# A change to a kernel

A Trainium2 kernel in raw Bass. Each change is traced through the code before it is run; then its result is given, and at the end why.

## The inputs

From the reference program:

~~~python
D_MODEL = 2048
BATCH = 1
SEQ = 256
DEPTH = 1
MIX_WIDTH = D_MODEL
CONV_WIDTH = MIX_WIDTH // 2
CONV_GROUPS = 8
CONV_K = 3
ATTN_WIDTH = MIX_WIDTH - CONV_WIDTH
N_DIFF_HEADS = 8
DIFF_DK = ATTN_WIDTH // N_DIFF_HEADS // 2
DIFF_DV = 2 * DIFF_DK
FFN_DIM = 5632
Q_BLOCK = 128
EPS = 1e-6
IN_COLS = 3 * CONV_WIDTH + 3 * ATTN_WIDTH
kernel_name = "hybrid_conv_diffattn_macaron_block"
_drawn_inputs = setup_inputs
def setup_inputs(seed: int = 0) -> dict:
    key = jax.random.key(seed)
    ks = jax.random.split(key, 20)
    f32 = jnp.float32
    def w(k, shape, fan_in):
        return jax.random.normal(k, shape, f32) * fan_in ** -0.5
    def gain(k, shape):
        return 1.0 + 0.05 * jax.random.normal(k, shape, f32)
    return {
        "x": jax.random.normal(ks[0], (BATCH, SEQ, D_MODEL), f32),
        "ffn1_norm": gain(ks[1], (DEPTH, D_MODEL)),
        "ffn1_w_gate": w(ks[2], (DEPTH, D_MODEL, FFN_DIM), D_MODEL),
        "ffn1_w_up": w(ks[3], (DEPTH, D_MODEL, FFN_DIM), D_MODEL),
        "ffn1_w_down": w(ks[4], (DEPTH, FFN_DIM, D_MODEL), FFN_DIM),
        "mix_norm": gain(ks[5], (DEPTH, D_MODEL)),
        "w_in": w(ks[6], (DEPTH, D_MODEL, IN_COLS), D_MODEL),
        "conv_w": w(ks[7], (DEPTH, CONV_K, CONV_WIDTH), CONV_K),
        "lambda_q1": 0.1 * jax.random.normal(ks[8], (DEPTH, DIFF_DK), f32),
        "lambda_k1": 0.1 * jax.random.normal(ks[9], (DEPTH, DIFF_DK), f32),
        "lambda_q2": 0.1 * jax.random.normal(ks[10], (DEPTH, DIFF_DK), f32),
        "lambda_k2": 0.1 * jax.random.normal(ks[11], (DEPTH, DIFF_DK), f32),
        "subln_w": gain(ks[12], (DEPTH, DIFF_DV)),
        "w_out": w(ks[13], (DEPTH, MIX_WIDTH, D_MODEL), MIX_WIDTH),
        "ffn2_norm": gain(ks[14], (DEPTH, D_MODEL)),
        "ffn2_w_gate": w(ks[15], (DEPTH, D_MODEL, FFN_DIM), D_MODEL),
        "ffn2_w_up": w(ks[16], (DEPTH, D_MODEL, FFN_DIM), D_MODEL),
        "ffn2_w_down": w(ks[17], (DEPTH, FFN_DIM, D_MODEL), FFN_DIM),
        "final_norm": gain(ks[18], (D_MODEL,)),
    }
def setup_inputs(seed=0):
    import zlib
    import numpy as np
    out = dict(_drawn_inputs(seed))
    spreads = {}
    factors = {'lambda_k1': 8.0, 'lambda_q2': 8.0, 'subln_w': 2.925, 'ffn2_norm': 3.661}
    for name, (base, spread) in spreads.items():
        noise = np.random.default_rng([zlib.crc32(name.encode()), seed]).standard_normal(out[name].shape)
        drawn = base * np.exp(spread * noise) if base else spread * noise
        out[name] = __import__('jax').numpy.asarray(drawn.astype(out[name].dtype))
    for name, factor in factors.items():
        out[name] = (out[name] * factor).astype(out[name].dtype)
    return out
~~~

## The kernel

This version passes the check below. Parts that the changes do not touch are left out, as marked.

~~~python
import concourse.bass as bass
from concourse import mybir
from contextlib import ExitStack
F32 = mybir.dt.float32
F32R = mybir.dt.float32r
I32 = mybir.dt.int32
ALU = mybir.AluOpType
ACT = mybir.ActivationFunctionType
P = 128
QUADS = 4
MOVED = 16 * QUADS * QUADS
D = 2048
# ... lines 13 to 25 left out
GROUPS = FFN // W
XG = D // W
# ... lines 28 to 41 left out
PAIRED = {Q: K, V: B}
# ... lines 43 to 46 left out
FIRST, LAST = GROUPS, GROUPS + 1
G, U, P1, P2, P3, P4, P5, P6, P7 = "G", "U", "P1", "P2", "P3", "P4", "P5", "P6", "P7"
CHAIN = (P1, P5, P3, P6, P7)
# ... lines 50 to 64 left out
    return ((ffn, c) in LATE_AFTER) + ((ffn, c) in MORE_AFTER)
# ... lines 66 to 71 left out
def forms_of(ffn, c):
    n, m = problems(ffn, c), problems(ffn, c + 1)
    out = []
    rest = [(c, p, q) for p in (P2, P4) for q in range(n)]
    chain = [(c + 1, p, q) for p in CHAIN for q in range(m)]
    after = LAST_AFTER if c == FIRST else CHAIN_AFTER.get((n, m), ())
    late = [(c, p, 0) for p in LATE] if (ffn, c) in LATE_AFTER else []
    more = [(c, p, 0) for p in MORE] if (ffn, c) in MORE_AFTER else []
    for kind, extra, after in ((G, rest + late, REST_AFTER.get(n, ()) + LATE_AFTER.get((ffn, c), ())),
                               (U, chain + more, after + MORE_AFTER.get((ffn, c), ()))):
        for k in range(plain_chunks(ffn, c)):
            out.append((c, kind, k))
# ... lines 84 to 92 left out
def mix_unit(u):
    if u in PAIRED:
        return (0, P1, 1, P5, 2, P3, 3, P6, 4, P7, P2, P4, 5)
# ... lines 96 to 100 left out
def skipped_chunks(u):
    return CD - len([k for k in mix_unit(u) if k not in CHAIN + (P2, P4)])
# ... lines 103 to 110 left out
def out_unit(g):
    if g == OUT_PAIR:
        return (0, P1, 1, P5, 2, P3, 3, P6, 4, P7, P2, 5, P4)
# ... lines 114 to 130 left out
BLOCK_FORMS |= {CH_MIX + f for f, (_, _, k) in enumerate(MIX_ORDER) if k in CHAIN + (P2, P4)}
BLOCK_FORMS |= {CH_OUT + f for f, (_, k) in enumerate(OUT_FORMS) if k in CHAIN + (P2, P4)}
# ... lines 133 to 135 left out
def snaps_before(ffn, c):
    return 4 * ((len(MIXED[0]) + MIX_PROBLEMS) * ffn + len([g for g in MIXED[ffn] if g < c]))
# ... lines 138 to 177 left out
def hybrid_block(nc, x_in, wg1, wu1, wd1, w_in, w_out, wg2, wu2, wd2, gf, columns, lambdas, out):
    ctx = ExitStack()
    with ctx:
# ... lines 181 to 251 left out
        x_kept = nc.dram_tensor("x_kept", [SEQ, D], F32).ap()
        gate = sb("gate", [P, TT, W])
# ... lines 254 to 304 left out
        def form_in(c, p, q):
            b11, b12, b22 = blocks(c)
            return {P1: b11, P5: b12, P3: b22, P6: b22, P7: b11, P2: b12, P4: b12}[p][q]
# ... lines 308 to 310 left out
        def out_form_in(p):
            b11, b12, b22 = mix_b11, part_s[K], part_s[V]
            return {P1: b11, P5: b12[:], P3: b22[:], P6: b22[:], P7: b11, P2: b12[:], P4: b12[:]}[p]
        def mix_form_in(p):
            return {P1: mix_b11, P5: mix_b12[:], P3: mix_b22[:], P6: mix_b22[:], P7: mix_b11, P2: mix_b12[:], P4: mix_b12[:]}[p]
# ... lines 316 to 343 left out
        snapped = sem("snapped")
# ... lines 345 to 350 left out
        upper_done = sem("upper_done")
        drained = [sem("drained_first"), sem("drained_second")]
# ... lines 353 to 357 left out
        hid_turned = sem("hid_turned")
        hid_moved = [sem("hid_moved_first"), sem("hid_moved_second")]
# ... lines 360 to 398 left out
        def _(sp):
# ... lines 400 to 405 left out
            def load_x(g, rows=x_in[0]):
                src = rows.rearrange("(t p) n -> p t n", p=P)[:, :, g * W:(g + 1) * W]
# ... lines 408 to 421 left out
            def feed_mix(j, u):
                for k in mix_unit(u):
                    if k in CHAIN + (P2, P4):
                        continue
# ... lines 426 to 428 left out
                    if u == K and k == 3:
                        sp.wait_ge(lo_ready, CH_MIX + MIX_AT[j, Q, P7] + 1)
# ... lines 431 to 444 left out
            def feed(ch, ffn, wg, wu, wd):
# ... lines 446 to 449 left out
                def block_free(c, p, q):
                    if c == FIRST:
                        sp.wait_ge(chunk_used, ch + AT[ffn, c - 1, P7, 1] + 1)
                        if p == P4:
                            sp.wait_ge(lo_ready, ch + AT[ffn, c - 1, P4, 1] + 1)
                    elif c == LAST:
                        sp.wait_ge(chunk_used, ch + AT[ffn, FIRST, G, 0])
                        if q == 0:
                            sp.wait_ge(lo_ready, ch + AT[ffn, FIRST, {P7: L7, P4: L4}[p], 0] + 1)
                    elif problems(ffn, c - 1) > q:
                        sp.wait_ge(lo_ready, ch + AT[ffn, c - 1, p, q] + 1)
                def load_b11(c):
                    for q in range(problems(ffn, c)):
                        block_free(c, P7, q)
# ... lines 464 to 473 left out
                def load_late_b11(c):
                    if c == FIRST:
                        sp.wait_ge(chunk_used, ch + AT[ffn, GROUPS - 1, U, 3] + 1)
                    else:
                        sp.wait_ge(lo_ready, ch + AT[ffn, LAST, P7, 0] + 1)
# ... lines 479 to 512 left out
                rows = x_kept if ffn else x_in[0]
# ... lines 514 to 521 left out
                for c in range(ROUNDS):
# ... lines 523 to 625 left out
                    if c + 1 < ROUNDS:
                        last = plain_chunks(ffn, c + 1) - 1
                        for k in range(last):
# ... lines 629 to 644 left out
                            if c + 1 == FIRST and k == 7:
                                sp.wait_ge(lo_ready, ch + AT[ffn, FIRST, P4, 0] + 1)
                                load_x(0, rows)
                                load_x(1, rows)
                            if c + 1 == LAST and k == 7:
                                sp.wait_ge(chunk_used, ch + AT[ffn, LAST, P7, 1] + 1)
                                load_x(2, rows)
                                load_x(3, rows)
# ... lines 653 to 657 left out
            def first_chunk(w):
                src = w[0].rearrange("(k p) n -> p k n", p=P)
                rows = x_in[0].rearrange("(t p) n -> p t n", p=P)
                h = W // 2
                sp.dma_start(x[:, :, 0:h], rows[:, :, 0:h]).then_inc(x_half, 16)
                sp.dma_start(raw[0][:, 0], src[:, 0, 0:W]).then_inc(half_loaded, 16)
                sp.dma_start(x[:, :, h:W], rows[:, :, h:W]).then_inc(x_loaded[0], 16)
                sp.dma_start(raw[0][:, 1], src[:, 1, 0:W]).then_inc(raw_loaded[0], 16)
            def project(base, w, order):
                b12, b22 = part_s[K], part_s[V]
                left, right = (w, OUT_PAIR * W), (w, (OUT_PAIR + 1) * W)
                for g, k in OUT_FORMS:
                    if k in CHAIN + (P2, P4):
                        continue
                    load(base + OUT_AT[g, k], w, order[out_skipped(g) + k], g * W)
                    if (g, k) == (OUT_PAIR - 1, 4):
                        sp.wait_ge(lo_ready, CH_MIX + MIX_AT[J - 1, V, P7] + 1)
# ... lines 675 to 702 left out
        def _(pe):
            def each_or_all(ends):
                return [(t,) for t in range(TT)] if ends else [tuple(range(TT))]
            def unit(f, second, hi, lo, tile, opens, ends, lower_ends=True):
                pe.wait_ge(hi_ready, f + 1)
                slot = f % RING
                for tiles in each_or_all(ends):
                    for t in tiles:
                        ts = slice(t * P, (t + 1) * P)
                        for kk in range(KC):
                            kt = KC * tile + kk
                            pe.matmul(bank[2 * second + t][:], hi[:, kt, ts], w_hi[slot][:, kk], start=(opens and kk == 0), stop=False)
                            pe.matmul(bank[2 * second + t][:], lo[:, kt, ts], w_hi[slot][:, kk], start=False, stop=False)
                    if 0 in tiles:
                        pe.wait_ge(lo_ready, f + 1)
                    for t in tiles:
                        ts = slice(t * P, (t + 1) * P)
                        for kk in range(KC):
                            mm = pe.matmul(bank[2 * second + t][:], hi[:, KC * tile + kk, ts], w_lo[slot][:, kk], start=False,
                                           stop=(ends and (t == 0 or lower_ends) and kk == KC - 1))
                    if ends and 0 in tiles:
                        mm.then_inc(upper_done, 1)
                mm.then_inc(chunk_used, 1)
            def chunk(f, ffn, c, second, k, opens, ends, rows=None):
                slot, first, on_sums = f % RING, 4 * (c % 2) + 2 * second, problems(ffn, c) > 0
                hi, lo = (xT_hi, xT_lo) if c < GROUPS else (hT_hi, hT_lo)
                pe.wait_ge(hi_ready, f + 1)
                for tiles in [rows] if rows else each_or_all(ends):
                    for t in tiles:
                        ts = slice(t * P, (t + 1) * P)
                        for kk in range(KC):
                            kt = KC * plain_chunk(ffn, c, k) + kk
                            pe.matmul(bank[first + t][:], hi[:, kt, ts], w_hi[slot][:, kk], start=(opens and kk == 0), stop=False,
                                      skip_group_check=on_sums)
                            pe.matmul(bank[first + t][:], lo[:, kt, ts], w_hi[slot][:, kk], start=False, stop=False,
                                      skip_group_check=on_sums)
                    if 0 in tiles:
                        pe.wait_ge(lo_ready, f + 1)
                    for t in tiles:
                        ts = slice(t * P, (t + 1) * P)
                        for kk in range(KC):
                            kt = KC * plain_chunk(ffn, c, k) + kk
                            mm = pe.matmul(bank[first + t][:], hi[:, kt, ts], w_lo[slot][:, kk], start=False,
                                           stop=(ends and kk == KC - 1), skip_group_check=on_sums)
                    if ends and 0 in tiles:
                        mm.then_inc(upper_done, 1)
                if TT - 1 in tiles:
                    mm.then_inc(chunk_used, 1)
            def product(f, to, hi, lo, opens=False, seen=False, on_sums=True):
# ... lines 752 to 754 left out
                for kk in range(KC):
                    pe.matmul(acc, hi[:, kk], w_hi[slot][:, kk], start=(opens and kk == 0), stop=False, skip_group_check=on_sums)
# ... lines 757 to 762 left out
            def drained_before(second, pair):
                if pair > 0:
                    pe.wait_ge(drained[second], pair * TT)
# ... lines 766 to 771 left out
            def block_product(ch, pr, ffn, c, p, q):
                f, mine, last = ch + AT[ffn, c, p, q], 4 * (c % 2), q == problems(ffn, c) - 1
                snaps = snaps_before(ffn, c)
# ... lines 775 to 778 left out
                if p == P1:
# ... lines 780 to 787 left out
                    product(f, mine + 3, a_hi[0][0], a_lo[0][0], opens=(q == 0), seen=last, on_sums=False)
                if p == P5:
                    pe.wait_ge(token_lo[q], token_use(ffn, c, q) + 1)
                    product(f, mine + 2, s_hi[1][1], s_lo[1][1], opens=(q == 0), seen=last, on_sums=False)
                if p == P3:
                    if q == 0:
                        pe.wait_ge(snapped, snaps + (1 if problems(ffn, c - 1) else 2))
                    product(f, mine + 2, s_hi[0][1], s_lo[0][1])
                if p == P6:
                    if q == 0:
                        pe.wait_ge(snapped, snaps + 2)
                    product(f, mine + 3, s_hi[0][0], s_lo[0][0], seen=last)
                if p == P7:
                    if q == 0:
                        pe.wait_ge(snapped, snaps + 3)
                    product(f, mine + 3, s_hi[1][0], s_lo[1][0], seen=last)
                if p == P2:
# ... lines 805 to 807 left out
            def late_product(ch, pr, ffn, c, p):
# ... lines 809 to 812 left out
                if p == L1:
                    drained_before(1, pr + c)
                    product(f, other + 3, a_hi[0][0], a_lo[0][0], opens=True, seen=True, on_sums=False)
                if p == L5:
# ... lines 817 to 820 left out
                    product(f, other + 2, s_hi[1][1], s_lo[1][1], opens=True, seen=True, on_sums=False)
# ... lines 822 to 833 left out
            def more_product(ch, pr, ffn, c, p):
# ... lines 835 to 838 left out
                if p == M1:
                    pe.wait_ge(late_added, added)
                    product(f, other + 3, a_hi[0][0], a_lo[0][0], opens=True, seen=True, on_sums=False)
                if p == M5:
                    pe.wait_ge(token_lo[0], late_token_use(ffn) + 2)
                    product(f, other + 2, s_hi[1][1], s_lo[1][1], opens=True, seen=True, on_sums=False)
# ... lines 845 to 879 left out
            def mix_product(j, u, p):
# ... lines 881 to 883 left out
                if p == P1:
                    pe.wait_ge(drained[1], (PR_MIX + 3 * j + u // 2) * TT)
                    product(f, 3, a_hi[0][0], a_lo[0][0], opens=True, seen=True, on_sums=False)
                if p == P5:
                    pe.wait_ge(token_lo[0], MIX_TOKENS + 1)
                    product(f, 2, s_hi[1][1], s_lo[1][1], opens=True, seen=True, on_sums=False)
                if p == P3:
                    pe.wait_ge(snapped, snaps + 2)
# ... lines 892 to 894 left out
                if p == P7:
                    pe.wait_ge(snapped, snaps + 3)
                    product(f, 3, s_hi[1][0], s_lo[1][0], seen=True)
                if p == P2:
# ... lines 899 to 908 left out
                    if kk == 0:
                        pe.wait_ge(turned_lo, TB_X1 + 1)
                    for t in range(TT):
                        pe.matmul(bank[t][:], xT_lo[:, kk, t * P:(t + 1) * P], w_hi[0][:, kk], start=False, stop=False)
                    pe.wait_ge(half_lo if kk == 0 else lo_ready, 1)
                    for t in range(TT):
                        mm = pe.matmul(bank[t][:], xT_hi[:, kk, t * P:(t + 1) * P], w_lo[0][:, kk], start=False, stop=False)
                mm.then_inc(chunk_used, 1)
            def banks_free(pair, second):
                if not (isinstance(pair, int) and pair == 0):
                    pe.wait_ge(drained[second], pair * TT)
            def turn(src, banks, t, done):
                for b in range(2):
                    for kk in range(2):
                        blk = 2 * b + kk
                        mm = pe.transpose(bank[banks[b]][:, kk * SEQ + t * P:kk * SEQ + (t + 1) * P],
                                          src[:, t, blk * P:(blk + 1) * P], ident[:])
                    if t == TT - 1:
                        mm.then_inc(done, 1)
            def turn_drained(tb, pair, second, src):
                pe.wait_ge(turned_lo, tb)
                for t in range(TT):
                    pe.wait_ge(drained[second], pair * TT + t + 1)
                    turn(src, T_HIGH, t, turned)
            def turn_half(b, g=0):
                banks = T_LOW if g % 2 == 0 else T_HIGH
                if g == 0:
                    pe.wait_ge(x_half if b == 0 else x_loaded[0], 16)
                for kk in range(2):
                    for t in range(TT):
                        mm = pe.transpose(bank[banks[b]][:, kk * SEQ + t * P:kk * SEQ + (t + 1) * P],
                                          x[:, t, g * W + (2 * b + kk) * P:g * W + (2 * b + kk + 1) * P], ident[:])
                mm.then_inc(turned, 1)
            def turn_x(g):
                if g >= 2:
                    pe.wait_ge(turned_lo, TB_X1 + 2 * (g - 1))
                pe.wait_ge(x_loaded[g], 16)
                for b in range(2):
                    turn_half(b, g)
            def feed_round(ch, pr, ffn, tbx, c, start=False, early=None):
                for g, kind, k in forms_of(ffn, c):
                    if kind in LATE:
                        late_product(ch, pr, ffn, g, kind)
                        continue
                    if kind in MORE:
                        more_product(ch, pr, ffn, g, kind)
                        continue
                    if kind not in (G, U):
                        block_product(ch, pr, ffn, g, kind, k)
                        continue
# ... lines 959 to 965 stand in the diff
                        pe.wait_ge(hid_lo, GROUPS * ffn + GROUPS - 1)
                    if c == FIRST and k == last:
                        pe.wait_ge(hid_lo, GROUPS * ffn + GROUPS)
                    if c == 0 and start and kind == G and k == 0:
                        first_unit()
                        turn_x(1)
                        continue
                    if c == 0 and kind == G:
                        pe.wait_ge(turned_lo, tbx + k + 1)
                    if ffn and c == LAST and second and k > last - RING + 1:
                        continue
                    if ffn and c == LAST and second and k == last - RING + 1:
                        for t in range(TT):
                            for kk in range(k, last + 1):
# ... lines 980 to 985 stand in the diff
                    if c == 0 and start and kind == G and k in (1, 3):
                        turn_x(2 + k // 2)
            def out_product(f, hi, lo, p):
                mine = 2 * (OUT_PAIR % 2)
                a_hi, a_lo = halves(hi[:, OUT_TILES:OUT_TILES + 2 * KC]), halves(lo[:, OUT_TILES:OUT_TILES + 2 * KC])
                s_hi, s_lo = halves(first_s_hi), halves(first_s_lo)
                if p == P1:
                    product(f, 5, a_hi[0][0], a_lo[0][0], opens=True, seen=True, on_sums=False)
                if p == P5:
                    pe.wait_ge(token_lo[0], OUT_TOKENS + 1)
                    product(f, 4, s_hi[1][1], s_lo[1][1], opens=True, seen=True, on_sums=False)
                if p == P3:
                    pe.wait_ge(out_added, 2)
                    product(f, 4, s_hi[0][1], s_lo[0][1], seen=True)
                if p == P6:
                    product(f, 5, s_hi[0][0], s_lo[0][0], seen=True)
                if p == P7:
                    pe.wait_ge(out_added, 3)
                    product(f, 5, s_hi[1][0], s_lo[1][0], seen=True)
                if p == P2:
                    product(f, mine, a_hi[0][1], a_lo[0][1])
                if p == P4:
                    product(f, mine + 1, a_hi[1][1], a_lo[1][1], seen=True, on_sums=False)
            def project(ch, pr, hi, lo, ready, order, early):
                for g, k in OUT_FORMS:
                    f = ch + OUT_AT[g, k]
                    if k in CHAIN + (P2, P4):
                        out_product(f, hi, lo, k)
                        continue
                    if k == 0:
                        banks_free(pr + g // 2, g % 2)
                    if g == 0:
                        ready(k)
                    unit(f, g % 2, hi, lo, order[out_skipped(g) + k], opens=(k == 0), ends=(k == CD - out_skipped(g) - 1),
                         lower_ends=(g != OUT_PAIR))
                    if k == 0 and g == 0:
                        early()
            def feed_forward(ch, pr, ffn, tbx, start, early=None):
                for c in range(ROUNDS):
                    feed_round(ch, pr, ffn, tbx, c, start=start, early=early if c == 0 else None)
            def scores(hb, h, j):
                if h == 0:
                    pe.wait_ge(part_moved, MOVED * (3 * j + 2))
                    pe.wait_ge(q_copied, j + 1)
                    pe.wait_ge(conv_copied, 2 * j)
                else:
                    pe.wait_ge(masked, hb + h)
                for c in range(2):
                    cs = slice(c * DK, (c + 1) * DK)
                    for t in range(TT):
# ... lines 1036 to 1071 left out
            for j, u, k in MIX_ORDER:
                pair, hb, tb = PR_MIX + 3 * j, HJ * j, TB_HEAD + HJ * j
                if k in CHAIN + (P2, P4):
                    mix_product(j, u, k)
                    continue
                if k == 0 and u in PAIRED.values():
                    pe.wait_ge(snapped, mix_snaps_before(j, u) + 4)
# ... lines 1079 to 1111 left out
        def _(act):
# ... lines 1113 to 1118 left out
            def high_product(f, ffn, c, p, q):
# ... lines 1120 to 1124 left out
                elif p == P2:
                    act.wait_ge(b12_loaded[q], 32 * (n + 1))
                else:
                    act.wait_ge(summed[q], SUMS * n + {P5: 1, P6: 2, P7: 3, P4: 4}[p])
                act.wait_ge(chunk_used, f - RING + 1)
                act.activation(w_hi[f % RING][:], form_in(c, p, q)[:], ACT.Copy).then_inc(hi_ready, 1)
            def snapshot(to, of, f, scale=1.0):
                act.wait_ge(chunk_used, f + 1)
                act.activation(to, bank[of][:], ACT.Copy, scale=scale).then_inc(snapped, 1)
# ... lines 1134 to 1145 left out
            def high_mix(f):
                j, u, p = MIX_ORDER[f] if f < MIX_FORMS else (J, Q, f - MIX_FORMS)
                if p not in CHAIN + (P2, P4):
# ... lines 1149 to 1155 left out
                elif p == P2:
                    act.wait_ge(b12_loaded[0], 32 * (n + 1))
                else:
                    act.wait_ge(summed[0], SUMS * n + {P5: 1, P6: 2, P7: 3, P4: 4}[p])
                act.wait_ge(chunk_used, CH_MIX + f - RING + 1)
                act.activation(w_hi[(CH_MIX + f) % RING][:], mix_form_in(p), ACT.Copy).then_inc(hi_ready, 1)
            def keep_part(j, u, p):
                second = PAIRED[u]
                of, to = {P1: (3, part_s[u][:, 0]), P5: (2, part_s[second][:, 1]),
                          P6: (3, part_s[second][:, 0]), P7: (3, part_s[u][:, 1])}[p]
# ... lines 1166 to 1168 left out
                snapshot(to, of, CH_MIX + MIX_AT[j, u, p], scale=rstd[:, {P1: 0, P6: 0, P5: 1, P7: 1}[p]:][:, 0:1])
# ... lines 1170 to 1187 left out
            def split_hidden(hid, c):
                act.wait_ge(hid_moved[hid // GROUPS], MOVED * (c + 1))
                act.activation(by_quads(hT_hi[:, bass.ds(BT * c, BT), :]), by_rows(turned_in), ACT.Copy).then_inc(hid_hi, 1)
# ... lines 1191 to 1223 left out
            def unit_done(ch_end, pair, second, t):
                if t == 0:
                    act.wait_ge(upper_done, pair * 2 + second + 1)
                else:
                    act.wait_ge(chunk_used, ch_end)
            def feed_round(ch, pr, ffn, norm, c, start=False, early=None):
# ... lines 1230 to 1234 left out
                def gated(t):
                    unit_done(ch + AT[ffn, c, G, plain_chunks(ffn, c) - 1] + 1, pr + c, 0, t)
                    act.activation(gate[:, t], bank[4 * (c % 2) + t][:], ACT.Silu, scale=rstd[:, t:t + 1]).then_inc(drained[0], 1)
                def free_before(second):
                    if pr + c > 0:
                        act.wait_ge(drained[second], (pr + c) * TT)
# ... lines 1241 to 1254 left out
                def open_gate_lower():
                    snapshot(bank[4 * (nx % 2) + 1][:], 4 * (nx % 2) + 3, done(P7))
                for i, (g, kind, k) in enumerate(ahead_of(ffn, c)):
                    at = g - c, kind, k
                    if start and i == 0:
                        split_first(2)
                    if kind in (G, U):
                        high(ch + AT[ffn, g, kind, k])
                    elif kind is None and ffn == 0:
                        high_mix(k)
                    elif kind in LATE + MORE:
                        high_late(ch + AT[ffn, g, kind, k], ffn, g, kind)
                    elif kind:
                        high_product(ch + AT[ffn, g, kind, k], ffn, g, kind, k)
# ... lines 1269 to 1274 left out
                    if c == 0:
                        if at == (1, P1, 0):
                            split_tokens(1, 0, token_use(ffn, 1, 0) + 1)
                        if at == (0, U, 2):
# ... lines 1279 to 1281 left out
                            gated(0)
                            gated(1)
# ... lines 1284 to 1289 left out
                        if at == ((1, P7, 1) if m == 2 else (0, U, 7)):
                            keep_up_upper()
                        if at == ((1, G, 0) if m == 2 else (1, P2, 0)):
                            open_gate_lower()
                        continue
                    if c == 1 and n == 1 and at == (0, U, 1):
                        split_tokens(1, 1, 2 * ffn + 1)
                    if c == GROUPS - 1 and at == (0, U, 1):
                        split_tokens(FIRST, 0, token_use(ffn, FIRST, 0) + 1)
                    if c == FIRST:
                        if at == (0, G, 12):
                            split_hidden(hid_of(ffn), GROUPS - 1)
                        if at == (0, G, 7):
                            split_tokens(LAST, 1, 2 * ffn + 2)
                        if at == (0, G, 16) and ffn:
                            act.activation(spare_out[:], spare[:], ACT.Sqrt)
                        if at == (0, U, 3):
                            squared(0)
                        if at == (1, P3, 1):
                            keep_up_lower()
                            open_gate_upper()
                        if at == (0, U, 16) and ffn == 0:
                            split_block(0, 0)
                        if at == (1, P7, 1):
                            keep_up_upper()
                        if at == (1, G, 0):
                            open_gate_lower()
                    elif c == LAST:
                        if at == (0, G, 3):
                            squared(1)
                        if at == (0, G, 6):
                            act.wait_ge(chunk_used, ch + AT[ffn, LAST, P7, 0] + 1)
                            split_tokens(LAST, 0, late_token_use(ffn) + 1)
                        if at == (0, G, 14) and ffn == 0:
                            act.wait_ge(lo_ready, ch + AT[ffn, LAST, L7, 0] + 1)
                            split_block(0, 1)
                        if at == (0, U, 12 if ffn else 3):
                            squared(2)
                        if at == (0, U, 1) and ffn:
                            act.wait_ge(chunk_used, ch + AT[ffn, LAST, L7, 0] + 1)
                            split_tokens(LAST, 0, late_token_use(ffn) + 2)
                        if at == (0, U, 8) and ffn == 0:
                            act.wait_ge(chunk_used, ch + AT[ffn, LAST, L7, 0] + 1)
                            split_tokens(LAST, 0, MIX_TOKENS + 1)
                        if at == (0, U, 14) and ffn == 0:
                            split_block(0, 2)
                        if at == (1, None, RING - 1):
                            squared(3)
                    elif n == 2 and m == 2:
                        if at == (1, P3, 1):
# ... lines 1340 to 1346 stand in the diff
                        if at == (1, G, 1):
                            gated(0)
                            open_gate_lower()
                        if at == (1, P2, 1):
# ... lines 1351 to 1362 stand in the diff
                        if at == (1, P2, 0):
                            gated(0)
                        if at == (1, G, 1):
                            gated(1)
                    elif m == 2:
                        if at == (1, P3, 1):
                            keep_up_lower()
                        if at == (0, U, 3):
                            split_hidden(hid_of(ffn), c - 1)
                        if at == (1, P6, 1):
                            open_gate_upper()
                        if at == (1, P7, 0):
                            keep_up_upper()
                        if at == (1, G, 0):
                            open_gate_lower()
                        if at == (1, P2, 0):
                            gated(0)
                        if at == (1, P2, 1):
                            gated(1)
                    elif m == 1:
                        if at == (0, U, 2):
                            split_hidden(hid_of(ffn), c - 1)
                        if at == (0, U, 3):
                            keep_up_lower()
                        if at == (1, P6, 0):
                            open_gate_upper()
                        if at == (0, U, 5):
                            keep_up_upper()
                        if at == (1, G, 0):
                            open_gate_lower()
                        if at == (1, P2, 0):
                            gated(0)
                        if at == (1, G, 1):
                            gated(1)
            def hid_of(ffn):
                return GROUPS * ffn
            def split_last(tb, r):
                act.wait_ge(gcol_ready, r + XG)
                split_x(tb, T_HIGH, gcol, xT_hi, BT * (XG - 1))
            def split_block(r, g):
                act.wait_ge(gcol_ready, r + g + 1)
                act.wait_ge(block_moved, MOVED * (r * (XG - 1) // XG + g + 1))
                for b in range(BT):
                    a = act.activation(xT_hi[:, BT * g + b].rearrange("p (t q i) -> p t q i", t=TT, q=QUADS),
                                       turned_in[:, :, b].rearrange("p q t i -> p t q i"), ACT.Copy, scale=gcol[:, b:b + 1])
                    if b % 2:
                        a.then_inc(turned_hi, 1)
            def high_out(f):
                p = OUT_FORMS[f][1] if f < len(OUT_FORMS) else None
                if p not in CHAIN + (P2, P4):
# ... lines 1413 to 1418 left out
                elif p == P2:
                    act.wait_ge(b12_loaded[0], 32 * (OUT_GROUPS_BEFORE + 1))
                else:
                    act.wait_ge(summed[0], SUMS * OUT_GROUPS_BEFORE + {P5: 1, P6: 2, P7: 3, P4: 4}[p])
# ... lines 1423 to 1462 left out
            for f, (j, u, k) in enumerate(MIX_ORDER):
# ... lines 1464 to 1466 left out
                if k in (P1, P5, P6, P7):
# ... lines 1468 to 1473 left out
                for step in mix_steps(u, k) if k not in CHAIN + (P2, P4) else ():
# ... lines 1475 to 1503 left out
                if u == X and k == 1 and j == J - 1:
                    act.wait_ge(chunk_used, CH_MIX + MIX_AT[J - 1, V, P7] + 1)
# ... lines 1506 to 1516 left out
        def _(dve):
# ... lines 1518 to 1525 left out
            def low_mix(f):
                j, u, p = MIX_ORDER[f] if f < MIX_FORMS else (J, Q, f - MIX_FORMS)
                n = mix_groups_before(j, u)
                low(CH_MIX + f, mix_form_in(p) if p in CHAIN + (P2, P4) else None)
# ... lines 1530 to 1543 left out
                if p == P2:
# ... lines 1545 to 1551 left out
            def out_tokens():
                tiles = slice(OUT_TILES, OUT_TILES + 2 * KC)
                dve.wait_ge(chunk_used, CH_MIX + MIX_AT[J - 1, V, P7] + 1)
# ... lines 1555 to 1564 left out
            def token_blocks(c, q, ch, ffn):
# ... lines 1566 to 1572 left out
                if c == FIRST:
                    dve.wait_ge(chunk_used, ch + AT[ffn, FIRST - 1, P7, 0] + 1)
# ... lines 1575 to 1618 left out
            def split_hidden(hid, c):
                dve.wait_ge(hid_hi, hid + c + 1)
                tiles = bass.ds(BT * c, BT)
                dve.tensor_tensor(by_quads(hT_lo[:, tiles, :]), by_rows(turned_in), by_quads(hT_hi[:, tiles, :]).bitcast(F32),
                                  ALU.subtract).then_inc(hid_lo, 1)
# ... lines 1624 to 1654 left out
            def unit_done(ch_end, pair, second, t):
                if t == 0:
                    dve.wait_ge(upper_done, pair * 2 + second + 1)
# ... lines 1658 to 1664 left out
            def feed_round(ch, pr, ffn, c, start=False, early=None):
                n, m, nx, hid = problems(ffn, c), problems(ffn, c + 1), c + 1, GROUPS * ffn
                (b11, b12, b22), q0, r = blocks(nx), (XG, 3 * XG)[ffn], (0, 2 * XG)[ffn]
                def add_kept(g):
                    dve.wait_ge(snapped, snaps_before(ffn, c) + 4)
# ... lines 1670 to 1673 left out
                def settle(g):
                    b, second, end = GROUPS + g // 2, g % 2, ffn and g == XG - 1
# ... lines 1676 to 1683 left out
                    if g == 0:
                        dve.wait_ge(hid_lo, hid + GROUPS)
# ... lines 1686 to 1689 left out
                    for t in range(TT):
                        unit_done(ch + AT[ffn, b, U if second else G, plain_chunks(ffn, b) - 1] + 1, pr + b, second, t)
                        dve.scalar_tensor_tensor(out=turn_in[:, t], in0=bank[4 * (b % 2) + 2 * second + t][:], scalar=0.5,
                                                 in1=x[:, t, g * W:(g + 1) * W], op0=ALU.mult, op1=ALU.add)\
                           .then_inc(drained[second], 1)
# ... lines 1695 to 1742 left out
                def fourth_sum(g, q):
                    _, b12, b22 = blocks(g)
                    dve.wait_ge(lo_ready, ch + AT[ffn, g, P2, q] + 1)
                    dve.tensor_tensor(b12[q][:], b12[q][:], b22[q][:], ALU.subtract).then_inc(summed[q], 1)
                def up_sums(b):
                    if b > 0:
                        dve.wait_ge(hid_lo, hid + b)
                    if problems(ffn, b):
                        dve.wait_ge(snapped, snaps_before(ffn, b) + 4)
# ... lines 1752 to 1765 left out
                for i, (g, kind, k) in enumerate(ahead_of(ffn, c)):
                    at = g - c, kind, k
                    if start and i == 0:
                        split_first(2)
                    if kind is None and k == RING - 1:
# ... lines 1771 to 1820 left out
                    if kind in (G, U):
                        low(ch + AT[ffn, g, kind, k])
                    elif kind is None and ffn == 0:
                        low_mix(k)
                    elif kind in LATE + MORE:
                        low(ch + AT[ffn, g, kind, k], late_form_in(kind))
                    elif kind:
                        low(ch + AT[ffn, g, kind, k], form_in(g, kind, k))
                    if kind is None and k == RING - 1 and ffn == 0:
# ... lines 1830 to 1835 left out
                    if c == FIRST:
# ... lines 1837 to 1854 left out
                        if at == (0, G, 13):
                            split_hidden(hid, GROUPS - 1)
# ... lines 1857 to 1880 left out
                        if at == (1, P2, 0):
                            fourth_sum(nx, 0)
                        if at == (1, P2, 1):
                            fourth_sum(nx, 1)
                        continue
                    if c == LAST:
# ... lines 1887 to 1936 left out
                        continue
# ... lines 1938 to 1969 left out
                            if m == 2:
                                second_sum(1)
                            third_sum(0)
                        if at == (1, P6, 0) and m == 2:
                            third_sum(1)
                    if c == 1 and n == 1:
                        if at == (0, G, 5):
                            token_blocks(1, 1, ch, ffn)
                            token_sum(1, 1, 2 * ffn)
                        if at == (0, U, 0):
                            first_sum(0)
                        if at == (1, P1, 1):
                            first_sum(1)
                        if at == (1, P5, 0):
                            split_tokens(1, 1, 2 * ffn)
                        if at == (1, P3, 1):
                            second_sum(0)
                        if at == (0, U, 3):
                            second_sum(1)
                        if at == (1, P6, 1):
                            third_sum(0)
                        if at == (0, U, 4):
                            third_sum(1)
                            split_hidden(hid, c - 1)
                    if n == 2:
                        if at == (0, P4, 0):
                            fourth_sum(c, 1)
                            times_gate(ffn, pr, c)
                        if at == (0, P4, 1):
                            turn_upper()
                        if m == 2:
                            if at == (0, U, 0):
                                first_sum(0)
                            if at == (1, P1, 0):
                                turn_lower()
                            if at == (1, P1, 1):
                                first_sum(1)
                            if at == (1, P3, 1):
                                second_sum(0)
                                second_sum(1)
                            if at == (1, P6, 1):
                                third_sum(0)
                            if at == (0, U, 2):
                                third_sum(1)
                            if at == (0, U, 3) and c < GROUPS - 2:
                                split_hidden(hid, c - 1)
                        else:
                            if at == (0, G, 3):
                                turn_lower()
                            if at == (1, P1, 0):
# ... lines 2020 to 2028 stand in the diff
                            turn_upper()
                        if at == (0, G, 4):
                            turn_lower()
                        if m == 1:
                            if at == (0, U, 0):
                                first_sum(0)
                            if at == (1, P3, 0):
                                second_sum(0)
                            if at == (0, U, 3):
                                split_hidden(hid, c - 1)
                            if at == (0, U, 4):
                                third_sum(0)
                    if c > 0 and n == 0:
                        if at == (0, G, 4):
                            up_sums(c - 1)
                            times_gate(ffn, pr, c)
                            turn_upper()
                        if at == (0, G, 5):
                            turn_lower()
                        if at == (0, U, 2):
                            split_hidden(hid, c - 1)
# ... lines 2050 to 2059 stand in the diff
                        if start:
                            lambda_dots()
                        up_sums(c)
            def split_last(tb):
                split_x(tb + 2 * (XG - 1), T_HIGH, gcol, xT_hi, xT_lo, BT * (XG - 1))
            def split_block(tb, g):
                for b in range(BT):
                    if b % 2 == 0:
                        dve.wait_ge(turned_hi, tb + 2 * g + b // 2 + 1)
                    for t in range(TT):
                        ts = slice(t * P, (t + 1) * P)
                        v = dve.scalar_tensor_tensor(
                            out=xT_lo[:, BT * g + b, ts].rearrange("p (q i) -> p q i", q=QUADS), in0=turned_in[:, :, b, t],
                            scalar=gcol[:, b:b + 1], op0=ALU.mult, op1=ALU.subtract,
                            in1=xT_hi[:, BT * g + b, ts].bitcast(F32).rearrange("p (q i) -> p q i", q=QUADS))
                    if b % 2:
                        v.then_inc(turned_lo, 1)
            def low_out(f):
                p = OUT_FORMS[f][1] if f < len(OUT_FORMS) else None
                in_pair = f < len(OUT_FORMS) and OUT_FORMS[f][0] == OUT_PAIR
                b12, b22, n = part_s[K], part_s[V], SUMS * OUT_GROUPS_BEFORE
                low(CH_OUT + f, out_form_in(p) if p in CHAIN + (P2, P4) else None)
                if p == P1:
                    dve.wait_ge(b11_loaded[0], 16 * (OUT_GROUPS_BEFORE + 1))
                    dve.wait_ge(b12_loaded[0], 32 * OUT_GROUPS_BEFORE + 16)
                    dve.tensor_tensor(b12[:], b12[:], mix_b11, ALU.subtract).then_inc(summed[0], 1)
                if p == P3:
                    dve.wait_ge(lo_ready, CH_OUT + f + 1)
                    dve.wait_ge(summed[0], n + 1)
                    dve.tensor_tensor(b22[:], b22[:], b12[:], ALU.subtract).then_inc(summed[0], 1)
                if p == 3 and in_pair:
                    out_add(1)
                    dve.wait_ge(lo_ready, CH_OUT + OUT_AT[OUT_PAIR, P1] + 1)
                    dve.wait_ge(summed[0], n + 2)
                    dve.tensor_tensor(mix_b11, b22[:], mix_b11, ALU.subtract).then_inc(summed[0], 1)
                if p == P2:
                    out_add(2)
                    dve.wait_ge(lo_ready, CH_OUT + f + 1)
                    dve.tensor_tensor(b12[:], b12[:], b22[:], ALU.subtract).then_inc(summed[0], 1)
            def out_add(i):
                p, of, far, t = ((P1, 5, 0, 0), (P5, 4, 1, 1), (P6, 5, 1, 0), (P3, 4, 1, 0), (P7, 5, 0, 1), (P7, 5, 1, 1))[i]
                cs = slice((OUT_PAIR + far) * W, (OUT_PAIR + far + 1) * W)
                dve.wait_ge(x_saved, 1 + XG)
                dve.wait_ge(chunk_used, CH_OUT + OUT_AT[OUT_PAIR, p] + 1)
                if i in (3, 5):
                    dve.wait_ge(out_added, {3: 3, 5: 2}[i])
                dve.tensor_tensor(x[:, t, cs], bank[of][:], x[:, t, cs], ALU.add).then_inc(out_added, 1)
            def project(pr, q, r, early):
                def settle(b):
                    cs = slice(b * W, (b + 1) * W)
                    dve.wait_ge(x_saved, r + 1)
# ... lines 2111 to 2120 left out
                for f, (g, k) in enumerate(OUT_FORMS):
                    if (g, k) in OUT_SETTLED_AT:
                        settle(g)
                    if g == OUT_PAIR:
# ... lines 2125 to 2128 left out
                        if k == P7:
                            out_add(4)
                        if k == P2:
# ... lines 2132 to 2199 left out
            for f, (j, u, k) in enumerate(MIX_ORDER):
                pair, hb, tb = PR_MIX + 3 * j, HJ * j, TB_HEAD + HJ * j
                if f + 1 == MIX_FORMS or MIX_ORDER[f + 1][1] != u:
# ... lines 2203 to 2209 left out
                    elif u != C:
                        dve.wait_ge(snapped, mix_snaps_before(j, u) + 4)
# ... lines 2212 to 2216 left out
                for step in mix_steps(u, k) if k not in CHAIN + (P2, P4) else ():
# ... lines 2218 to 2359 left out
def kernel(**inputs):
# ... lines 2361 to 2364 left out
    rows = [_np.asarray(inputs[n]).reshape(-1, P) for n in ('ffn1_norm', 'mix_norm', 'ffn2_norm', 'subln_w', 'conv_w')]
    inputs = dict(inputs, columns=_np.concatenate(rows).T, lambdas=_np.concatenate(
# ... lines 2367 to 2369 left out
    for name in _INS:
        a = _np.ascontiguousarray(inputs[name])
        arrays[f"in_{name}_dram"] = a
        args.append(nc.dram_tensor(f"in_{name}_dram", a.shape, _mybir.dt.from_np(a.dtype), kind="ExternalInput").ap())
    for i, (shape, dtype) in enumerate(_OUTS):
        dt = _mybir.dt.from_np(_np.dtype(dtype))
        args.append(nc.dram_tensor(f"out_{i}_dram", shape, dt, kind="ExternalOutput").ap())
# ... lines 2377 to 2380 left out
~~~

## The check

Each version is built for the chip and then run in the instruction-level simulator with its race detector on. The run must end, and the outputs must be finite and agree with the reference within bounds. A version can fail by a data race, a semaphore race, a deadlock, NaN or inf, wrong values, a read of memory that it has not written, or a refusal by the build. The simulator fills memory that was never written with NaN and refuses most reads of bytes that still belong to an earlier tile.

## Change 1, to the kernel above

~~~diff
--- before.py
+++ after.py
@@ -959,7 +959,7 @@
                     second = kind == U
                     last = plain_chunks(ffn, c) - 1
                     if k == 0 and problems(ffn, c) and not second:
-                        pe.wait_ge(snapped, snaps_before(ffn, c) + 4)
+                        pe.wait_ge(snapped, snaps_before(ffn, c) + (3 if c == FIRST else 4))
                     if k == 0 and not problems(ffn, c):
                         drained_before(second, pr + c - (c > 0))
                     if c == FIRST and k == 0:
@@ -980,6 +980,11 @@
                                 chunk(ch + AT[ffn, c, kind, kk], ffn, c, second, kk, opens=False, ends=(kk == last), rows=(t,))
                         continue
                     f = ch + AT[ffn, c, kind, k]
+                    if c == FIRST and kind == G and k == 0:
+                        chunk(f, ffn, c, second, k, opens=False, ends=False, rows=(0,))
+                        pe.wait_ge(snapped, snaps_before(ffn, c) + 4)
+                        chunk(f, ffn, c, second, k, opens=False, ends=False, rows=(1,))
+                        continue
                     chunk(f, ffn, c, second, k, opens=(k == 0 and not problems(ffn, c)), ends=(k == last))
                     if early and kind == G and k == 1:
                         early()
@@ -1340,7 +1345,7 @@
                             keep_up_lower()
                         if at == (1, P6, 1):
                             open_gate_upper()
-                        if at == ((1, P2, 0) if c == GROUPS - 2 else (0, U, 2)):
+                        if at == ((1, P2, 1) if c == GROUPS - 2 else (0, U, 2)):
                             split_hidden(hid_of(ffn), c - 1)
                         if at == (1, P7, 0):
                             keep_up_upper()
@@ -1351,12 +1356,11 @@
                             gated(1)
                     elif n == 2:
                         if at == (1, P3, 0):
+                            split_hidden(hid_of(ffn), c - 1)
                             keep_up_lower()
                         if at == (1, P6, 0):
                             open_gate_upper()
                         if at == (0, U, 3):
-                            split_hidden(hid_of(ffn), c - 1)
-                        if at == (1, P7, 0):
                             keep_up_upper()
                         if at == (1, G, 0):
                             open_gate_lower()
@@ -2020,9 +2024,9 @@
                                 first_sum(0)
                             if at == (1, P3, 0):
                                 second_sum(0)
+                                split_hidden(hid, c - 1)
                             if at == (1, P6, 0):
                                 third_sum(0)
-                                split_hidden(hid, c - 1)
                     if n == 1:
                         if at == (0, G, 3):
                             times_gate(ffn, pr, c)
@@ -2050,10 +2054,10 @@
                     if m == 2:
                         if at == (1, G, 1):
                             fourth_sum(nx, 0)
+                        if at == (1, P2, 1):
                             if c == GROUPS - 2:
                                 dve.wait_ge(chunk_used, ch + AT[ffn, nx, P7, 1] + 1)
                                 split_hidden(hid, c - 1)
-                        if at == (1, P2, 1):
                             up_sums(c)
                     if m == 1 and at == (1, G, 2):
                         fourth_sum(nx, 0)
~~~

### Trace

1. The diff, in order.
   - PE `feed_round`: FIRST's entry wait on `snapped` drops from +4 to +3.
   - PE: FIRST's `G`, 0 is split into `rows=(0,)`, a wait for +4, then `rows=(1,)`.
   - ACT, n=2 and m=2: at `c == GROUPS - 2`, `split_hidden` moves from (1,P2,0) to (1,P2,1).
   - ACT, n=2 with the other m: `split_hidden` moves from (0,U,3) to (1,P3,0), ahead of `keep_up_lower`. `keep_up_upper` moves from (1,P7,0) to (0,U,3).
   - DVE, same round: `split_hidden` moves from (1,P6,0) to (1,P3,0).
   - DVE, m=2: the `chunk_used` wait and the split move from (1,G,1) to (1,P2,1), before `up_sums(c)`.

2. Which bank does row 0 of FIRST need? SEQ 256 over P 128 gives TT=2. FFN 5632 over W 512 gives GROUPS=11, so FIRST=11 and its first bank is 4*(11%2)=4. Gate rows use banks 4 and 5. `open_gate_lower` is `snapshot(bank[4 * (nx % 2) + 1][:], 4 * (nx % 2) + 3, done(P7))`, so it reads bank 7 and writes bank 5. ACT's order is keep lower, open upper, keep upper, open lower, so +3 covers everything before that last snapshot. Row 0 matmuls touch bank 4 only, while snapshot 4 touches 7 and 5. There is no shared bank.

3. Does row 1 see the seeded bank 5? `pe.wait_ge(snapped, ... + 4)` stands before its first matmul, and the increment is attached to ACT's own activation. The Trainium skill's PSUM page says ACT writes leave `has_written` alone. Both halves keep `opens=False`, which is what the old call evaluated to with `problems(ffn, FIRST) > 0`, so the flags of this unit are unchanged.

4. Are the counters right after the split? For `rows=(0,)`, `if TT - 1 in tiles` tests 1 in (0,) and gives no `chunk_used`. For `rows=(1,)` it gives one. `ends=False` gives no `upper_done` in either. The total is one, as before. Row 1 skips the `lo_ready` wait, but row 0 passed it on the same queue. The `continue` bypasses `early` (k == 1) and the `c == 0` turns; neither applies here.

5. Can the new wait form a cycle? ACT issues `high` for (1,G,0) before `open_gate_lower`, which needs only P7 on PE. PE has issued P7 before G,0. Row 0 needs hi and lo of that unit, and neither waits for row 1. The wait is met.

6. Round c=9 (GROUPS-2). ACT runs `split_hidden(hid, 8)` at (1,P2,1), and DVE waits there for `hid_hi >= hid+9` after its own `low`. ACT's `high` for that form is issued before the split, so both reach it. `up_sums(9)` waits `hid_lo >= hid+9`, which the split now just above it supplies; reversed, it would block. DVE keeps the P7,1 guard. ACT has passed `open_gate_lower` at (1,G,1), which waits for P7, so its write also follows the guarded reads.

7. Round c=10, n=2, with the other branch using q=0 forms. DVE turns the lower hidden rows at (0,G,3) and the upper at (0,P4,1). `forms_of` handles G and its rest forms before U and the chain, so both precede P3. ACT's wait `hid_moved >= MOVED*10` therefore does not depend on FIRST's P3. DVE calls `second_sum(0)` first, then waits for `hid_hi`; ACT supplies it before `keep_up_lower`. PE's P3 may wait for snapshot 1, but the split does not wait for that P3.

8. Is `keep_up_upper` at (0,U,3) still after P6 is fed? It waits for P6 to finish. If (0,U,3) preceded (1,P6,0), ACT would block before feeding P6. `CHAIN_AFTER` is left out. The branch lists P3, P6, (0,U,3), P7, and `mix_unit` has `3, P6, 4, P7`, a plain chunk between P6 and P7. That fits P6, U3, P7, under which snapshot 3 comes after snapshot 2 and before P7, which waits for +3. The printed lines do not prove it.

9. Does the earlier split of group 9 overwrite live tiles? It formerly followed `keep_up_lower`, hence P5. Allocation of hT and token buffers is left out. GROUPS-1's P7,1 is already covered by step 6, and no printed reader of group 9's tiles precedes FIRST, which waits `hid_lo >= GROUPS*ffn + 10`. The next move into `turned_in` is in left-out lines, but releasing it earlier still follows both splits.

10. No certain fault is found. The riskiest access is row 0 of bank 4 under +3, closed by the bank numbers of snapshot 4 and by the +4 wait before row 1. The residual risk is the unseen order of U3 against P6, where the failure would be a hang. The forecast is a pass.

Verdict before the run: it passes the check (chance of passing: 79 in 100).

### Result

The version failed with a data race.

~~~text
RaceCondition: Single-core race (core 0)
WRITE(gate) without proper synchronization with prior op READ(gate) that updates hid_moved_first to 2064, but this WRITE only waited on hid_moved_first >= 2048. The prior op is SDMA packets on SWDGE queue 0 (qPoolDynamic) engines 0,1,2,3,4,5,6,7,8,9,10,11,12,13,14,15 (#128 on engine 0).
Prior Instruction I-18233 :  PL DMACopy wait:S[hid_turned]>=9 out=[dt.float32@turn_in_set:[[1024, 32], [1, 256]]] in=[dt.float32@gate_set:[[1024, 32], [1, 256]]] queue=qPoolDynamic mode=Copy oob_is_err=True cce_op=AluOpType.bypass single_packet=False ant_dge_precooked=False  update:S[hid_moved_first]+=16
Current Instruction I-11970 : ACT Activation wait:S[upper_done]>=19 out=[dt.float32@gate_set:[[1024, 128], [1, 512]]] in=[dt.float32@bank4_set:[[512, 128], [1, 512]], 0, dt.float32@rstd_set:[[2, 128], [1, 1]], 0] func=ActivationFunctionType.Silu  update:S[drained_first]++1
~~~

## Trying a fix

The message sets ACT's Silu into `gate` against a `qPoolDynamic` DMA that reads `gate`. The Silu waits for `upper_done` >= 19, so pair 9, second 0: `gated(0)` of round c=9, reading bank 4. The DMA waits for `hid_turned` >= 9 and is the first increment past 2048, so it belongs to hidden group 8. ACT has seen only MOVED*8 = 2048, from round 8's split. Before the change `split_hidden(hid_of(ffn), 8)` at (1,P2,0) waited for MOVED*9 = 2304 before `gated(0)` at (1,G,1). The change moved that split, and its wait, to (1,P2,1), behind the Silu. One repair is to let all of group 8's moves finish before `gated(0)`. A wait there keeps the split late; moving the split back would undo the change. In the other moved ACT split, (1,P3,0) still precedes the gating.

~~~diff
--- before.py
+++ after.py
@@ -1351,4 +1351,5 @@
                             keep_up_upper()
                         if at == (1, G, 1):
+                            act.wait_ge(hid_moved[ffn], MOVED * c)
                             gated(0)
                             open_gate_lower()
~~~

At c=9 the wait asks for 2304, every increment of group 8's moves, so the Silu follows all their reads of `gate`. ACT formerly made the same wait one step earlier, and those moves need neither this Silu nor the later split, so no cycle is expected. In other rounds of the branch the split at (0,U,2) has likely met it. The remaining risk is round 10, which the first failure may have hidden: the unprinted place of (0,U,3) against P6. Chance of passing: 82 in 100.

The patched version passed the check.

The run confirms the wait for `MOVED * c` before `gated(0)`, though the patched version was not run on a chip. It cures the fault and gives up the freedom to gate before group 8's moves end. In the branch's other rounds the split at (0,U,2) waits for that count; `forms_of` puts that form before (1,G,1), but ACT's `ahead_of`, which sets the order of its steps, is left out. "moving the split back would undo the change" is too strong: it would undo one line. The U3 and P6 placement passed with it, but was not tested alone.

## Why change 1 failed

The DMA page of the Trainium skill gives the rule: of a DMA's completion count, only the full count means that all its data has landed; by then its reads of the source are over too. Before the change, the count awaited inside ACT's `split_hidden` protected `gate`, because that call came ahead of `gated(0)`. A chip could overwrite hidden values before they are moved. Harm there depends on timing and was not run.

The trace in hindsight. Step 6 went wrong. It traced `split_hidden(hid, 8)` against `hid_lo` and `up_sums(9)`, for deadlock and for the data split out, but never asked what else ACT's `hid_moved` wait protected. It even used the decisive order: ACT "has passed `open_gate_lower` at (1,G,1)" when it reaches (1,P2,1). The same `if` begins with `gated(0)`, which writes `gate[:, t]`. The open question was who still reads `gate` at that point.

Step 9 asked only about `turned_in` and the hT tiles, the far end of that move, and only for round 10.

Step 10 named bank 4 under +3 as the riskiest access; the message does not concern it. Step 8 took `mix_unit`'s order as support for a feed round's order, which is a different schedule and no evidence. The patched version keeps change 1's U3 and P6 placement and passed, so that hang did not occur. The counts in steps 2 and 4 hold.

To carry over. When a helper that contains a wait moves later on its queue, list every read and write it now follows instead of precedes, and check whether that wait was what ordered one of them after a DMA's or another engine's access to the same bytes, such as a DMA's read of its source buffer.
